# A change to a kernel

A Trainium2 kernel in raw Bass. Each change is traced through the code before it is run; then its result is given, and at the end why.

## The inputs

From the reference program:

~~~python
D_MODEL = 1024
BATCH = 1
SEQ = 256
DEPTH = 2
GRID_W = 64
CTX_LEN = 256
N_MIXERS = 4
DIFF_MIXER = 0
NA_MIXER = 1
GQA_MIXER = 2
CONV_MIXER = 3
HEAD_DIM = 64
ATTN_SCALE = HEAD_DIM ** -0.5
DIFF_HEADS = D_MODEL // (2 * HEAD_DIM)
NA_HEADS = D_MODEL // HEAD_DIM
NA_WR = 8
NA_WC = 16
NA_QC = 16
NA_KC = NA_QC + NA_WC
GQA_Q_HEADS = D_MODEL // HEAD_DIM
GQA_KV_HEADS = 4
GQA_GROUP = GQA_Q_HEADS // GQA_KV_HEADS
ROPE_THETA = 10000.0
Q_BLOCK = 128
CONV_WIDTH = 3
N_EXPERTS = 16
N_GROUPS = 4
GROUP_SIZE = N_EXPERTS // N_GROUPS
GROUP_SCORE_TOPK = 2
TOPK_GROUPS = 1
TOP_K = 2
EXPERT_FF = 512
NORM_EPS = 1e-6
NEG_INF = -1e30
kernel_name = 'hybrid_interleaved_diffusion_trunk_shared_router_moe'
_drawn_inputs = setup_inputs
def setup_inputs(seed: int = 0) -> dict:
    key = jax.random.key(seed)
    keys = iter(jax.random.split(key, 64))
    def nrm(shape, scale):
        return jax.random.normal(next(keys), shape, jnp.float32) * scale
    def gain(shape):
        return 1.0 + nrm(shape, 0.02)
    n_a, n_b, n_c, n_d = (len(range(m, DEPTH, N_MIXERS)) for m in range(N_MIXERS))
    d = D_MODEL
    fan = d ** -0.5
    return {
        'x': nrm((BATCH, SEQ, d), 1.0),
        'c': nrm((BATCH, d), 1.0),
        'ctx': nrm((BATCH, CTX_LEN, d), 1.0),
        'c_ctx': nrm((d,), 1.0),
        'ada_w': nrm((DEPTH, d, 6 * d), 0.5 * fan),
        'ada_b': nrm((DEPTH, 6 * d), 0.02),
        'norm1_g': gain((DEPTH, d)),
        'norm2_g': gain((DEPTH, d)),
        'final_norm_g': gain((d,)),
        'diff_w_qkv': nrm((n_a, d, 3 * d), fan),
        'diff_w_o': nrm((n_a, d, d), fan),
        'diff_lambda_q1': nrm((n_a, HEAD_DIM), 0.1),
        'diff_lambda_k1': nrm((n_a, HEAD_DIM), 0.1),
        'diff_lambda_q2': nrm((n_a, HEAD_DIM), 0.1),
        'diff_lambda_k2': nrm((n_a, HEAD_DIM), 0.1),
        'diff_subln_g': gain((n_a, 2 * HEAD_DIM)),
        'na_w_qkv': nrm((n_b, d, 3 * d), fan),
        'na_w_o': nrm((n_b, d, d), fan),
        'na_rpb': nrm((n_b, NA_HEADS, 2 * NA_WR - 1, 2 * NA_WC - 1), 0.1),
        'gqa_w_qkv': nrm((n_c, d, (GQA_Q_HEADS + 2 * GQA_KV_HEADS) * HEAD_DIM), fan),
        'gqa_w_o': nrm((n_c, GQA_Q_HEADS * HEAD_DIM, d), fan),
        'gqa_q_norm_g': gain((n_c, HEAD_DIM)),
        'gqa_k_norm_g': gain((n_c, HEAD_DIM)),
        'conv_w_in': nrm((n_d, d, 3 * d), fan),
        'conv_w': nrm((n_d, CONV_WIDTH, d), CONV_WIDTH ** -0.5),
        'conv_w_out': nrm((n_d, d, d), fan),
        'router_w': nrm((d, N_EXPERTS), fan),
        'router_bias': nrm((N_EXPERTS,), 0.01),
        'moe_w_gate': nrm((DEPTH, N_EXPERTS, d, EXPERT_FF), fan),
        'moe_w_up': nrm((DEPTH, N_EXPERTS, d, EXPERT_FF), fan),
        'moe_w_down': nrm((DEPTH, N_EXPERTS, EXPERT_FF, d), EXPERT_FF ** -0.5),
    }
def setup_inputs(seed=0):
    import zlib
    import numpy as np
    out = dict(_drawn_inputs(seed))
    spreads = {}
    factors = {'final_norm_g': 9.164, 'diff_subln_g': 3.757, 'na_rpb': 25.848}
    for name, (base, spread) in spreads.items():
        noise = np.random.default_rng([zlib.crc32(name.encode()), seed]).standard_normal(out[name].shape)
        drawn = base * np.exp(spread * noise) if base else spread * noise
        out[name] = jnp.asarray(drawn.astype(out[name].dtype))
    for name, factor in factors.items():
        out[name] = (out[name] * factor).astype(out[name].dtype)
    return out
~~~

## The kernel

This version passes the check below. Parts that the changes do not touch are left out, as marked.

~~~python
import math
from contextlib import ExitStack
import numpy as np
import concourse.bass as bass
from concourse import mybir
F32 = mybir.dt.float32
F32R = mybir.dt.float32r
I32 = mybir.dt.int32
ALU = mybir.AluOpType
ACT = mybir.ActivationFunctionType
X_AXIS = mybir.AxisListType.X
P = 128
D = 1024
KC = D // P
SEQ = 256
CTX = 256
LAYERS = 2
TILES = (SEQ + CTX) // P
CTX_TILES = CTX // P
GRID_W = 64
GRID_H = SEQ // GRID_W
HD = 64
SCALE = HD ** -0.5
EPS = 1e-6
DIFF_HEADS = D // (2 * HD)
NA_HEADS = D // HD
NA_WR, NA_WC = 8, 16
RPB_H, RPB_W = 2 * NA_WR - 1, 2 * NA_WC - 1
ROPE_THETA = 10000.0
LAMBDA_INIT = 0.8 - 0.6 * math.exp(-0.3 * 0)
N_EXP, N_GRP = 16, 4
GRP = N_EXP // N_GRP
FF = 512
STRIP = 512
NEG = 1e30
NO_ROW = 100000
SLOTS = 64
GROUPS = P // SLOTS
MAX_BLOCKS = N_EXP + (2 * (SEQ + CTX) - N_EXP) // SLOTS
BLK_COLS = MAX_BLOCKS + 1
LIMITS = 2 * (SEQ + CTX) // SLOTS // 2
TILES_OF = [list(range(TILES)), list(range(CTX_TILES, TILES))]
CONST_PARTS = [("ident", P), ("mirror", P), ("before", P), ("slot", SLOTS), ("half", 1), ("limit", LIMITS), ("block", BLK_COLS), ("rev_expert", N_EXP),
# ... lines 44 to 49 left out
CONST_COLS = _at
VEC_ROWS = {"c_ctx": (0, 8), "c": (8, 16), "norm1": (16, 32), "norm2": (32, 48), "subln": (48, 49)}
N_VEC = 49
def constants():
    t = np.zeros((P, CONST_COLS), np.float32)
    def put(name, a):
        lo, hi = CONST_AT[name]
        t[:, lo:hi] = a
# ... lines 58 to 83 left out
def build_trunk(nc, x, c, ctx, c_ctx, ada_w, ada_b, norm1_g, norm2_g, final_norm_g, diff_w_qkv, diff_w_o,
# ... lines 85 to 87 left out
    with ExitStack() as stack:
        def sb(name, shape, dt=F32):
            return stack.enter_context(nc.sbuf_tensor(name, shape, dt))
        def sem(name):
            return stack.enter_context(nc.semaphore(name))
        with ExitStack() as shared:
            def part(name, shape):
                return shared.enter_context(nc.sbuf_tensor(name, shape, F32R))
# ... lines 96 to 106 left out
        with nc.sbuf_tensor("expert_sets", [P, 2, 3, KC * STRIP], F32) as expert_sets:
# ... lines 108 to 115 left out
        qT = sb("qT", [P, KC, TILES * P])
        kT = sb("kT", [P, KC, TILES * P])
        bias = sb("bias", [P, NA_HEADS, 6, GRID_W])
# ... lines 119 to 128 left out
        att = sb("att", [P, 4, 8])
# ... lines 130 to 135 left out
        ps = stack.enter_context(nc.psum_tensor("ps", [P, 8, 512], F32))
        vec_rows = val[:, 1, 0:P]
        adab_rows = val[:, 2, 0:P]
        lam_in = val[:, 3, 0:4 * HD].rearrange("p (a b) -> p a b", b=HD)
        NORM_AT = {"1 of 0": 0, "sub": TILES, "2 of 0": TILES + 1, "1 of 1": 2 * TILES + 1, "2 of 1": 3 * TILES + 1}
        def norm_step(name):
            return NORM_AT[name] + 1
        def squares(name):
            return NORM_AT[name] + (name == "1 of 0")
        FG = FF // GROUPS
        DG = D // GROUPS
        blk_in = qT[:, 0, :]
        blk_inT = qT[:, 1, :].rearrange("p (k t) -> p k t", t=P)
        blk_silu = qT[:, 2, 0:FG]
        blk_act = qT[:, 3, 0:FG]
        blk_actT = qT[:, 4, 0:FG].rearrange("p (k t) -> p k t", t=P)
        blk_out = kT[:, 0, :]
        q_odd0 = bias[:].rearrange("p h r c -> p (h r c)")[:, 0:KC * TILES * P].rearrange("p (k t) -> p k t", k=KC)
        last_gate0 = [bias[:].rearrange("p h r c -> p (h r c)")[:, s * D:(s + 1) * D] for s in range(2)]
        oh_slot = kT[:, 2, :].rearrange("p (q s) -> p q s", s=SLOTS)
        oh_blk = kT[:, 3:5, :].rearrange("p a b -> p (a b)").rearrange("p (i q s) -> p i q s", i=2, s=BLK_COLS)
        above = kT[:, 4, :]
        rt = kT[:, 5:7, :].rearrange("p a b -> p (a b)").rearrange("p (i w) -> p i w", w=TILES * N_EXP)
        slot_tab = rt[:, 0, 0:2 * BLK_COLS]
        ones = kT[:, 1, 0:P]
        h_dram = [nc.dram_tensor(f"h_rows_{l}", [TILES * P, D], F32).ap() for l in range(LAYERS)]
        y_dram = [nc.dram_tensor(f"expert_rows_{l}", [2 * TILES * P, D], F32).ap() for l in range(LAYERS)]
        mod_dram = [nc.dram_tensor(f"mod_rows_{l}", [96, P], F32) for l in range(LAYERS)]
        def const(name, n=None):
            lo, hi = CONST_AT[name]
            return cst[:, lo:hi]
# ... lines 167 to 175 left out
        s_set = sem("fills_done")
# ... lines 177 to 181 left out
        s_v = sem("vector_steps")
# ... lines 183 to 202 left out
        s_qc = [sem(f"qk_turned_copied_{l}") for l in range(LAYERS)]
        s_sc = [sem(f"scores_{l}") for l in range(LAYERS)]
        s_nm = [sem(f"maxima_{l}") for l in range(LAYERS)]
        s_ex = [sem(f"exps_{l}") for l in range(LAYERS)]
# ... lines 207 to 253 left out
        QKV = [diff_w_qkv, na_w_qkv]
        WO = [diff_w_o, na_w_o]
        ADA, ADA_QKV, ADA_ATT, ATT_STEP = 12, 4, 16, 3
# ... lines 257 to 264 left out
            def add(kind, j, entry, slot=None):
                global_slot = (plan_l[-1][4] + 1) % 3 if plan_l else slot_of_next
                index[kind, j] = len(plan_l)
                plan_l.append(entry + (global_slot if slot is None else slot,))
            def add_ada(a, slot=None):
                add("ada", a, (ada_w[a // ADA], a % ADA, s_ada, a + 1), slot)
            def add_qkv(g, slot=None):
                last = max(n for n, (gg, _) in enumerate(jobs) if gg == g)
                add("qkv", g, (QKV[l][0], g, s_qm[l], last + 1), slot)
# ... lines 274 to 293 left out
        def strip(l, j):
            return ring[:, strips[l][j][4]]
        def before_in_slot(l, slot, j):
            return max((i for i in range(j) if strips[l][i][4] == slot), default=None)
        def expert_slot(l, w):
            return (strips[l][-1][4] + 1 + w) % 3
        def expert_strip(l, w, which):
            return expert_sets[:, which, expert_slot(l, w), :].rearrange("p (k n) -> p k n", n=D if w == 2 else STRIP)
        def wait_strip(eng, l, j):
            slot = strips[l][j][4]
            eng.wait_ge(s_ld[l][slot], 16 * sum(entry[4] == slot for entry in strips[l][:j + 1]))
# ... lines 305 to 309 left out
        HALF_STRIPS = 2 * (6 + 2)
        HALF_INPUTS = [4 + 2 * len(t) for t in TILES_OF]
        def split_wo(eng, l, j):
            st = at[l]["wo", j]
            for half in range(2):
                ks = slice(half * KC // 2, (half + 1) * KC // 2)
                if eng is nc.scalar:
                    wait_strip(eng, l, st)
                    eng.wait_ge(s_sc[l], len(units[l]))
                    eng.copy(wo_high[:, j, ks], strip(l, st)[:, ks]).then_inc(s_whi, 1)
                else:
                    eng.wait_ge(s_whi, HALF_STRIPS * l + 12 + 2 * j + half + 1)
                    eng.tensor_tensor(w_low[:, strips[l][st][4], ks], strip(l, st)[:, ks], wo_high[:, j, ks],
                                      ALU.subtract).then_inc(s_wlo, 1)
        def split_out(eng, l, m):
            t = TILES_OF[l][m]
            for half in range(2):
                ks, cols = slice(half * KC // 2, (half + 1) * KC // 2), slice(t * P, (t + 1) * P)
                if eng is nc.scalar:
                    eng.wait_ge(s_oc[l], 2 * m + half + 1)
                    if m >= 2:
                        eng.wait_ge(s_wm[l], 2 * (m - 1))
                    eng.copy(o_high[:, m % 2, ks], hT[:, ks, cols]).then_inc(s_xhi, 1)
                else:
                    eng.wait_ge(s_xhi, sum(HALF_INPUTS[:l]) + 4 + 2 * m + half + 1)
                    eng.tensor_tensor(x_low[:, ks, cols], hT[:, ks, cols], o_high[:, m % 2, ks],
                                      ALU.subtract).then_inc(s_xlo, 1)
        def split_weights(eng, l, p, half):
# ... lines 338 to 342 left out
            if eng is nc.scalar:
# ... lines 344 to 348 left out
                elif p > 1:
                    first = [pos[0] for pos in qkv_pos[l]].index(p - 1)
                    eng.wait_ge(s_qm[l], first)
                eng.copy(high, strip(l, st)[:, ks]).then_inc(s_whi, 1)
            else:
                eng.wait_ge(s_whi, number + 1)
                eng.tensor_tensor(w_low[:, strips[l][st][4], ks], strip(l, st)[:, ks], high,
                                  ALU.subtract).then_inc(s_wlo, 1)
        def split_inputs(eng, l, s, half):
            ks, cols = slice(half * KC // 2, (half + 1) * KC // 2), slice(s * CTX, s * CTX + (CTX, SEQ)[s])
            number = sum(HALF_INPUTS[:l]) + 2 * s + half
            if eng is nc.scalar:
                for copied in (s_heA, s_heD):
                    eng.wait_ge(copied[l], s * KC // 2 + (half + 1) * KC // 4)
                eng.copy(x_high[:, ks, cols], hT[:, ks, cols]).then_inc(s_xhi, 1)
            else:
                eng.wait_ge(s_xhi, number + 1)
                eng.tensor_tensor(x_low[:, ks, cols], hT[:, ks, cols], x_high[:, ks, cols],
                                  ALU.subtract).then_inc(s_xlo, 1)
        STREAM_BANKS = [(0, 1, 2, 3), (2, 3, 6, 7)]
        def stream_in(eng, l, s):
            for half in range(2):
                j = 2 * half + (eng is nc.vector)
                eng.wait_ge(s_ht[l][s], j + 1)
                for c in range(2):
# ... lines 374 to 377 left out
                    if eng is nc.scalar:
                        eng.activation(dst, src, ACT.Identity, bias=shift, scale=scale).then_inc(s_heA[l], 1)
                    else:
                        eng.tensor_scalar(dst, src, scale, shift, ALU.mult, ALU.add).then_inc(s_heD[l], 1)
# ... lines 382 to 397 left out
        N_QK = [sum(i is not None for i in qk_index[l]) for l in range(LAYERS)]
        units = [[(t, h) for t in TILES_OF[0] for h in range(DIFF_HEADS)],
                 [(t, h) for t in TILES_OF[1] for h in range(NA_HEADS)]]
        def mod_banks(a):
            return (6, 7) if a < ADA_ATT else (6, 6)
        def mod_part(a):
            return bias[:].rearrange("p h r c -> p (h r c)")[:, KC * TILES * P:KC * TILES * P + STRIP]
        def key_tiles(t):
            return CTX_TILES if t < CTX_TILES else TILES
        NT = [len(t) for t in TILES_OF]
        HALF = D // 2
        VECTOR_LOADS = 7
        LATE_LOADS = 6
        block = stack.enter_context(nc.Block())
        @block.sync
        def _(sp):
            def small(dst, src):
                sp.dma_start(dst, src).then_inc(s_small, 16)
# ... lines 416 to 422 left out
            def load_strip(l, j):
                src, g, _, _, slot = strips[l][j]
                last = before_in_slot(l, slot, j)
                if last is not None:
                    _, _, used, value, _ = strips[l][last]
                    sp.wait_ge(used, value)
                sp.dma_start(strip(l, j), src.rearrange("(k p) n -> p k n", p=P)[:, :, g * STRIP:(g + 1) * STRIP]) \
                    .then_inc(s_ld[l][slot], 16)
            for j in range(2):
                load_strip(0, j)
            sp.dma_start(resid[:, 0:CTX_TILES], ctx.rearrange("a (t p) d -> p (a t) d", p=P)).then_inc(s_x, 16)
            sp.dma_start(resid[:, CTX_TILES:TILES], x.rearrange("a (t p) d -> p (a t) d", p=P)).then_inc(s_x, 16)
            load_strip(0, 2)
            for i, v in enumerate((diff_lambda_q1, diff_lambda_k1, diff_lambda_q2, diff_lambda_k2)):
                sp.dma_start(lam_in[:, i, :], v.broadcast_to([P, HD])).then_inc(s_late, 16)
            sp.dma_start(rbias[:], router_bias.partition_broadcast(P)).then_inc(s_late, 16)
            sp.dma_start(rw[:], router_w.rearrange("(k p) e -> p k e", p=P)).then_inc(s_late, 16)
            def load_rows(l, targets):
                for dst, piece, s in targets:
                    src = bass.AP(mod_dram[l], (piece * KC * 2 + s) * P, [[0, P], [2 * P, KC], [1, P]])
                    sp.dma_start(dst.rearrange("p (k n) -> p k n", n=P), src).then_inc(s_rows, 16)
# ... lines 444 to 453 left out
            def store_h(l, tiles):
                for n in tiles:
                    sp.wait_ge(s_h[l], n + 1)
                    sp.dma_start(h_dram[l][n * P:(n + 1) * P, :], tokm[:, TILES_OF[l][n]]).then_inc(s_hst[l], 16)
            def expert_weights(l, w, e, which):
                w_dram = (moe_w_gate, moe_w_up, moe_w_down)[w][l].rearrange("e (k p) n -> e p k n", p=P)
                sp.dma_start(expert_strip(l, w, which), w_dram[bass.ds(e, 1)].rearrange("a p k n -> p (a k) n")) \
                    .then_inc(m_wl[l][w], 16)
            def first_expert(l, ws):
                for w in ws:
                    _, _, used, value, _ = strips[l][before_in_slot(l, expert_slot(l, w), len(strips[l]))]
                    sp.wait_ge(used, value)
                    expert_weights(l, w, 0, 1)
# ... lines 467 to 491 left out
            def load_expert_rows(l, n):
                sp.wait_ge(m_sc[l], n * 16 + 32)
                for m, t in enumerate(TILES_OF[l]):
                    if m >= 2:
                        sp.wait_ge(s_cb[l], m - 1)
                    for k in range(2):
                        src = y_dram[l][k * TILES * P + m * P:k * TILES * P + (m + 1) * P, :]
                        sp.dma_start(val[:, 2 * (m % 2) + k], src).then_inc(s_yl[l][m % 2], 16)
            sp.wait_ge(s_modR, 2)
            sp.dma_start(mod_dram[1].ap(), mod_rows[:]).then_inc(s_modD, 16)
            sp.wait_ge(s_sc[0], len(units[0]))
            load_rows(0, [(last_gate0[s], 5, s) for s in range(2)])
            first_expert(0, (0,))
# ... lines 505 to 514 left out
            for par in range(2):
                for h in range(NA_HEADS):
                    src = bass.AP(na_rpb.tensor, h * RPB_H * RPB_W + (NA_WR - 1 - 2 - par) * RPB_W + NA_WC - GRID_W,
                                  [[1, GRID_W], [RPB_W, 6], [1, GRID_W]])
                    sp.dma_start(bias[par * GRID_W:(par + 1) * GRID_W, h], src).then_inc(s_bias, 16)
            for j in range(3, len(strips[1])):
                load_strip(1, j)
# ... lines 522 to 535 left out
        def _(pool):
            def in_turn():
                pool.sem_inc(s_turn, 1)
            fills = [0]
            def fill(dst, value):
                fills[0] += 1
                pool.memset(dst, value).then_inc(s_set, 1)
                pool.wait_ge(s_set, fills[0])
            fill(cond[:], 0.0)
            fill(qT[HD:P], 0.0)
            fill(q_odd0[0:HD], 0.0)
            for l in range(LAYERS):
                pool.wait_ge(s_wm[l], 2 * NT[l])
                fill(ones, 1.0)
                h_rows = h_dram[l][0:NT[l] * P].rearrange("n (g f) -> (n g) f", g=GROUPS)
                made = y_dram[l].rearrange("n (g f) -> (n g) f", g=GROUPS)
                pool.memset(blk_in, 0.0).then_inc(m_ix[l], 1)
                pool.wait_ge(m_ix[l], 1)
                pool.wait_ge(s_idx[l], 1)
                n = pool.value_load(plan[0:1, N_EXP:], min_val=1, max_val=MAX_BLOCKS)
# ... lines 556 to 589 left out
                in_turn()
                pool.indirect_dma_start(made, bass.IndirectOffsetOnAxis(ap=scatter_idx[:], axis=0), blk_out, None,
                                        bounds_check=last_made, oob_is_err=False).then_inc(m_sc[l], 16)
                if l == 0:
                    pool.wait_ge(m_dn[0], n + 1)
                    pool.wait_ge(m_xt[0], n + 1)
                    pool.wait_ge(m_xc[0], n + 1)
                    pool.wait_ge(m_ga[0], n * 16 + 16)
                    in_turn()
                    fill(qT[0:HD, :, 0:CTX], 0.0)
                    fill(qT[HD:P, :, CTX:], 0.0)
                    pool.wait_ge(s_small, 16 * VECTOR_LOADS)
                    pool.wait_ge(s_bias, 16 * 2 * NA_HEADS)
                    table = bias[:].rearrange("p h r c -> p (h r) c")
                    valid = const("valid").unsqueeze(1).to_broadcast([P, NA_HEADS * 6, GRID_W])
                    invalid = const("invalid").unsqueeze(1).to_broadcast([P, NA_HEADS * 6, GRID_W])
                    pool.tensor_tensor(table, table, valid, ALU.mult).then_inc(s_bias_done, 1)
                    pool.wait_ge(s_bias_done, 1)
                    pool.tensor_tensor(table, table, invalid, ALU.add).then_inc(s_bias_done, 1)
        @block.scalar
        def _(act):
            def square_rows(t, src, dst):
                act.activation(dst, src, ACT.Square, accum_out=stat[:, 0, t:t + 1]).then_inc(s_sq, 1)
            act.wait_ge(s_vec, 1)
            act.wait_ge(s_set, 1)
            for s in range(2):
                act.activation(cond[:, :, s], vec[:, 8 * s:8 * s + 8], ACT.Silu).then_inc(s_cond, 1)
            def copy_mod(a):
                act.wait_ge(s_ada, a + 1)
                if a >= 1:
                    act.wait_ge(s_adt, a)
                act.copy(mod_part(a), ps[:, mod_banks(a)[0]]).then_inc(s_adc, 1)
            def norm1(l, t):
                square_rows(t, resid[:, t], tokm[:, t])
                act.wait_ge(s_ms, norm_step(f"1 of {l}") + t)
                act.activation(stat[:, 2, t:t + 1], stat[:, 1, t:t + 1], ACT.Sqrt).then_inc(s_rt, 1)
            def weigh_first(l, m):
                act.wait_ge(s_yl[l][m % 2], 32 * (m // 2 + 1))
                y1 = val[:, 2 * (m % 2)]
                act.activation(y1, y1, ACT.Copy, scale=wts[:, 0, m:m + 1]).then_inc(s_w1[l], 1)
# ... lines 630 to 636 left out
            for l in range(LAYERS):
# ... lines 638 to 646 left out
                else:
                    for m in range(CTX_TILES, TILES):
                        weigh_first(0, m)
                    for t in range(CTX_TILES, TILES):
                        act.wait_ge(s_cb[0], t + 1)
                        norm1(1, t)
                def copy_turned(m, g, t):
                    act.wait_ge(s_qt[l], m + 1)
                    src = ps[:, 4 + m % 2].rearrange("p (k t) -> p k t", t=P)
                    kk = slice(4 * (g % 2), 4 * (g % 2) + 4)
                    if g >= 2:
                        act.copy(kT[:, kk, t * P:(t + 1) * P], src).then_inc(s_qc[l], 1)
                        return
                    if l == 1 and m == N_QK[1] - 4:
                        act.wait_ge(s_set, 6)
                    act.copy(qT[0:HD, kk, t * P:(t + 1) * P], src[0:HD])
                    odd, t0 = (q_odd0, t) if l == 0 else (qT, t - CTX_TILES)
                    act.copy(odd[HD:P, kk, t0 * P:(t0 + 1) * P], src[HD:P]).then_inc(s_qc[l], 1)
                last = None
                for n, (g, t) in enumerate(qkv_jobs[l]):
                    pos, job, is_last = qkv_pos[l][n]
                    if l == 1 and n == CTX_TILES:
                        stream_in(act, 1, 1)
                    if pos < 5 and job == (2 if pos == 0 else 1):
                        split_weights(act, l, pos + 1, 0)
                    if pos < 5 and is_last:
                        split_weights(act, l, pos + 1, 1)
                    if qkv_copy[l][n][0] == "act":
# ... lines 675 to 691 left out
                if l == 0:
                    def exps(u):
                        t, h = units[0][u]
                        nk = key_tiles(t) * P
                        act.wait_ge(s_nm[0], u + 1)
                        if u >= 3:
                            act.wait_ge(s_pt[0], u - 2)
                        for cc in range(2):
                            act.activation(hT[:, 2 * (u % 3) + cc, 0:nk], ps[:, 2 * (u % 2) + cc, 0:nk], ACT.Exp,
                                           bias=att[:, u % 3, cc:cc + 1],
                                           accum_out=att[:, u % 3, 4 + cc:5 + cc]).then_inc(s_ex[0], 1)
                    def copy_probs(u):
                        t, h = units[0][u]
                        nk = key_tiles(t) * P
                        act.wait_ge(s_pt[0], u + 1)
                        if u >= 2:
                            act.wait_ge(s_pv[0], u - 1)
                        act.copy(hT[:, 6 + u % 2, 0:nk], ps[:, (4, 7)[u % 2], 0:nk]).then_inc(s_pc[0], 1)
                    def copy_out(u):
                        t, h = units[0][u]
                        act.wait_ge(s_pv[0], u + 1)
                        act.activation(ps[:, 5, 2 * HD:4 * HD], ps[:, 5, 0:2 * HD], ACT.Square,
                                       accum_out=stat[:, 0, 8 * t + h:8 * t + h + 1]).then_inc(s_hs, 1)
                        act.copy(tokm[:, t, h * 2 * HD:(h + 1) * 2 * HD], ps[:, 5, 0:2 * HD]).then_inc(s_oe[0], 1)
                    U = len(units[0])
                    for u in range(U + 3):
# ... lines 718 to 727 left out
                else:
                    def copy_probs1(u):
                        act.wait_ge(s_pt[1], u + 1)
                        if u >= 2:
                            act.wait_ge(s_pv[1], u - 1)
                        act.copy(hT[:, 4 + u % 2], ps[:, (4, 7)[u % 2]]).then_inc(s_pc[1], 1)
                    U = len(units[1])
                    for u, (t, h) in enumerate(units[1]):
# ... lines 736 to 738 left out
                        act.activation(hT[:, u % 4], ps[:, u % 4], ACT.Exp, bias=att[:, u % 4, 0:1],
                                       accum_out=att[:, u % 4, 2:3]).then_inc(s_ex[1], 1)
                        if u >= 2:
                            copy_probs1(u - 2)
                    copy_probs1(U - 2)
                    copy_probs1(U - 1)
                def turned_out(m):
                    t = TILES_OF[l][m]
                    if l == 0 and m == 0:
                        act.wait_ge(s_lam, 3)
                    for hf in range(2):
                        act.wait_ge(s_ot[l], 2 * m + hf + 1)
                        dst = hT[:, 4 * hf:4 * hf + 4, t * P:(t + 1) * P]
                        src = ps[:, 4 + hf].rearrange("p (k t) -> p k t", t=P)
                        if l == 0:
                            act.activation(dst, src, ACT.Copy, scale=subln[:, 0:1]).then_inc(s_oc[l], 1)
                        else:
                            act.copy(dst, src).then_inc(s_oc[l], 1)
                def norm2(m):
                    t = TILES_OF[l][m]
                    act.wait_ge(s_we[l], 2 * m + 2)
                    act.wait_ge(s_ot[l], 2 * m + 2)
                    square_rows(t, resid[:, t], tokm[:, t])
                    act.wait_ge(s_ms, norm_step(f"2 of {l}") + m)
                    act.activation(stat[:, 2, t:t + 1], stat[:, 1, t:t + 1], ACT.Sqrt).then_inc(s_rt, 1)
                def turned_h(m):
                    t = TILES_OF[l][m]
                    act.wait_ge(s_h2t[l], 2 * m + 1)
                    act.copy(hT[:, 0:4, t * P:(t + 1) * P],
                             ps[:, 2].rearrange("p (k t) -> p k t", t=P)).then_inc(s_h2A[l], 1)
# ... lines 769 to 785 left out
                def block_inT():
                    act.copy(blk_inT, ps[:, 2].rearrange("p (k t) -> p k t", t=P)).then_inc(m_xc[l], 1)
                act.wait_ge(m_xt[l], 1)
                block_inT()
# ... lines 790 to 810 left out
        def _(dve):
            steps = [0]
            def step(ins):
                steps[0] += 1
                ins.then_inc(s_v, 1)
                dve.wait_ge(s_v, steps[0])
            def sync(ins, s, counts={}):
                counts[s.name] = counts.get(s.name, 0) + 1
                ins.then_inc(s, 1)
                dve.wait_ge(s, counts[s.name])
# ... lines 821 to 825 left out
            def mean_square(dst, src, n):
                return ts(dst, src, 1.0 / n, EPS, ALU.mult, ALU.add)
            def sum_mod(a):
                dve.wait_ge(s_adt, a + 1)
                part = ps[:, mod_banks(a)[1]].rearrange("p (c q s) -> p c s q", q=4, s=32)[:, :, 0:2, :]
                j = a % ADA
                sync(dve.tensor_reduce(mod[:, a // ADA, 4 * j:4 * j + 4], part, X_AXIS, ALU.add), s_adr)
            def modulation(l, first, last):
                cols = slice(first * KC, last * KC)
                b = adab[:, 48 * l + first * KC:48 * l + last * KC].unsqueeze(2).to_broadcast([P, (last - first) * KC, 2])
                step(tt(mod[:, l, cols], mod[:, l, cols], b, ALU.add))
                for piece, gain in ((1, 16), (4, 32)):
                    if first <= piece < last:
                        g = vec[:, gain + 8 * l:gain + 8 * l + 8].unsqueeze(2).to_broadcast([P, KC, 2])
                        m = mod[:, l, piece * KC:(piece + 1) * KC]
                        step(stt(m, m, 1.0, g, ALU.add, ALU.mult))
                dve.sem_inc(s_mod, 1)
            def modulation_rows(l):
                dve.wait_ge(s_modT, l + 1)
                if l == 1:
                    dve.wait_ge(s_modD, 16)
                dve.tensor_copy(mod_rows[:], ps[0:96, 6, 0:P]).then_inc(s_modR, 1)
            def norm1(l, t):
                dve.wait_ge(s_sq, squares(f"1 of {l}") + t)
                sync(mean_square(stat[:, 1, t:t + 1], stat[:, 0, t:t + 1], D), s_ms)
                dve.wait_ge(s_rt, norm_step(f"1 of {l}") + t)
                step(dve.reciprocal(stat[:, 3, t:t + 1], stat[:, 2, t:t + 1]))
                ts(tokm[:, t], resid[:, t], stat[:, 3, t:t + 1], None, ALU.mult).then_inc(s_xn[l], 1)
            def row(l, piece, t):
                s = int(t >= CTX_TILES)
                if l == 0 and piece == 3:
                    return last_gate0[s]
                return rows[:, 2 * piece + s if l == 0 else piece]
            def add_experts(l, m):
                t = TILES_OF[l][m]
                dve.wait_ge(s_w1[l], m + 1)
                y1, y2 = val[:, 2 * (m % 2)], val[:, 2 * (m % 2) + 1]
                step(stt(y1, y2, wts[:, 1, m:m + 1], y1, ALU.mult, ALU.add))
                step(tt(y1, y1, row(l, 3, t), ALU.mult))
                sync(tt(resid[:, t], resid[:, t], y1, ALU.add), s_cb[l])
            for l in range(LAYERS):
# ... lines 867 to 924 left out
                if l == 0:
                    sum_mod(ADA_ATT - 1)
                    def maxima(u):
                        t, h = units[0][u]
                        nk = key_tiles(t) * P
                        dve.wait_ge(s_sc[0], u + 1)
                        if u >= 3:
                            dve.wait_ge(s_ex[0], 2 * (u - 2))
                        dve.tensor_reduce(att[:, u % 3, 0:2], ps[:, 2 * (u % 2):2 * (u % 2) + 2, 0:nk], X_AXIS, ALU.max,
                                          negate=True).then_inc(s_nm[0], 1)
                    def probs(u):
                        t, h = units[0][u]
                        nk = key_tiles(t) * P
                        a = att[:, u % 3]
                        dve.wait_ge(s_ex[0], 2 * u + 2)
                        step(dve.reciprocal(a[:, 6:8], a[:, 4:6]))
                        p0, p1 = hT[:, 2 * (u % 3), 0:nk], hT[:, 2 * (u % 3) + 1, 0:nk]
                        step(ts(p1, p1, a[:, 7:8], lam[:, 5:6], ALU.mult, ALU.mult))
                        stt(p0, p0, a[:, 6:7], p1, ALU.mult, ALU.add).then_inc(s_pr, 1)
                    U = len(units[0])
# ... lines 945 to 956 left out
                    dve.wait_ge(s_oe[0], U)
                    sync(mean_square(stat[:, 1], stat[:, 0], 2 * HD), s_ms)
                    dve.wait_ge(s_rt, norm_step("sub"))
                    step(dve.reciprocal(stat[:, 3], stat[:, 2]))
                    def normalise_heads(m):
                        o = tokm[:, m].rearrange("p (h d) -> p h d", d=2 * HD)
                        r = stat[:, 3, 8 * m:8 * m + 8].unsqueeze(2).to_broadcast([P, DIFF_HEADS, 2 * HD])
                        tt(o, o, r, ALU.mult).then_inc(s_on, 1)
                    normalise_heads(0)
                else:
                    dve.wait_ge(s_bias_done, 2)
                    def scale_out(u):
                        t, h = units[1][u]
                        step(dve.reciprocal(att[:, u % 4, 3:4], att[:, u % 4, 2:3]))
                        dve.wait_ge(s_pv[1], u + 1)
                        ts(tokm[:, t, h * HD:(h + 1) * HD], ps[:, 5 + u % 2, 0:HD], att[:, u % 4, 3:4], None,
                           ALU.mult).then_inc(s_oe[1], 1)
                    for u, (t, h) in enumerate(units[1]):
                        a = att[:, u % 4]
                        lo = 2 - 2 * (t - CTX_TILES)
                        dve.wait_ge(s_sc[1], u + 1)
                        loc = ps[:, u % 4, CTX:CTX + SEQ]
                        step(tt(loc, loc, bias[:, h, lo:lo + GRID_H].rearrange("p r c -> p (r c)"), ALU.add))
                        dve.tensor_reduce(a[:, 0:1], ps[:, u % 4], X_AXIS, ALU.max, negate=True).then_inc(s_nm[1], 1)
                        if u >= 3:
                            scale_out(u - 3)
                    for u in range(len(units[1]) - 3, len(units[1])):
                        scale_out(u)
                split_wo(dve, l, 0)
# ... lines 986 to 996 left out
                def add_out(m, hf):
                    t = TILES_OF[l][m]
                    j = 2 * m + hf
                    cols = slice(hf * HALF, (hf + 1) * HALF)
                    dve.wait_ge(s_wm[l], j + 1)
                    step(tt(val[:, 0, cols], ps[:, j % 2], row(l, 0, t)[:, cols], ALU.mult))
                    sync(tt(resid[:, t, cols], resid[:, t, cols], val[:, 0, cols], ALU.add), s_we[l])
                def norm2(m):
                    t = TILES_OF[l][m]
                    dve.wait_ge(s_sq, squares(f"2 of {l}") + m)
                    sync(mean_square(stat[:, 1, t:t + 1], stat[:, 0, t:t + 1], D), s_ms)
                    dve.wait_ge(s_rt, norm_step(f"2 of {l}") + m)
                    step(dve.reciprocal(stat[:, 3, t:t + 1], stat[:, 2, t:t + 1]))
                    step(stt(tokm[:, t], resid[:, t], stat[:, 3, t:t + 1], row(l, 2, t), ALU.mult, ALU.mult))
                    sync(tt(tokm[:, t], tokm[:, t], row(l, 1, t), ALU.add), s_h[l])
                def turned_h(m):
                    t = TILES_OF[l][m]
                    dve.wait_ge(s_h2t[l], 2 * m + 2)
                    dve.tensor_copy(hT[:, 4:8, t * P:(t + 1) * P],
                                    ps[:, 3].rearrange("p (k t) -> p k t", t=P)).then_inc(s_h2D[l], 1)
# ... lines 1017 to 1025 left out
                def r3(i, a=nt, b=N_EXP, off=0):
                    return rt[:, i, off:off + a * b].rearrange("p (a b) -> p a b", b=b)
# ... lines 1028 to 1042 left out
                def first_best(dst, src, rev, a, b, tmp):
                    mx = rt[:, 15, 0:a]
                    step(dve.tensor_reduce(mx, src, X_AXIS, ALU.max))
                    step(tt(tmp, src, mx.unsqueeze(2).to_broadcast([P, a, b]), ALU.is_equal))
                    step(tt(tmp, tmp, rev.unsqueeze(1).to_broadcast([P, a, b]), ALU.mult))
                    step(dve.tensor_reduce(mx, tmp, X_AXIS, ALU.max))
                    step(tt(dst, tmp, mx.unsqueeze(2).to_broadcast([P, a, b]), ALU.is_equal))
# ... lines 1050 to 1067 left out
                def count_limits(dst, src, first, op):
                    last = NT[l] * P // SLOTS
                    c, b = src.shape[-1], last - first
                    lim = cst[:, limits + first:limits + last].unsqueeze(1).to_broadcast([P, c, b])
                    tmp = above[:, 0:c * b].rearrange("p (a b) -> p a b", b=b)
                    step(tt(tmp, src.unsqueeze(2).to_broadcast([P, c, b]), lim, op))
                    step(dve.tensor_reduce(dst, tmp, X_AXIS, ALU.add))
# ... lines 1075 to 1087 left out
                Q = 2 * nt
# ... lines 1089 to 1135 left out
        def _(pe):
            def turn(dst, src, rows_n=P):
                return pe.transpose(dst, src, ident[0:rows_n, 0:rows_n])
            def turn_mirrored(dst, src):
                return pe.matmul(dst, src, const("mirror"), start=True, stop=True)
# ... lines 1141 to 1144 left out
            pe.wait_ge(s_v, 2)
            pe.wait_ge(s_set, 1)
            def mod_products(a):
                wait_strip(pe, 0, at[0]["ada", a])
                if a >= 1:
                    pe.wait_ge(s_adc, a)
                    pe.wait_ge(s_adr, a)
                if a == ADA:
                    pe.wait_ge(s_modR, 1)
                for k in range(KC):
                    q = 32 * (k % 4)
                    mm = pe.matmul(ps[q:q + 32, mod_banks(a)[0], :], cond[:, k, :], strip(0, at[0]["ada", a])[:, k, :],
                                   start=(k < 4), stop=(k >= 4), skip_group_check=True)
                mm.then_inc(s_ada, 1)
            def mod_turn(a):
                pe.wait_ge(s_adc, a + 1)
                for k in range(4):
                    mm = turn(ps[:, mod_banks(a)[1], k * P:(k + 1) * P], mod_part(a)[:, k * P:(k + 1) * P])
                mm.then_inc(s_adt, 1)
            def modulation_rows(l):
                pe.wait_ge(s_mod, l + 2)
                turn(ps[0:96, 6, 0:P], mod[:, l].rearrange("p j s -> p (j s)")).then_inc(s_modT, 1)
# ... lines 1167 to 1169 left out
            for l in range(LAYERS):
                def turn_stream(s):
                    pe.wait_ge(s_xn[l], CTX_TILES * (s + 1))
                    if s == 1:
                        for copied in (s_heA, s_heD):
# ... lines 1175 to 1183 left out
                def turn_qk(n):
                    m = qk_index[l][n]
                    _, copied, value = qkv_copy[l][n]
                    pe.wait_ge(copied, value)
                    if m >= 2:
                        pe.wait_ge(s_qc[l], m - 1)
                    mirrored = l == 1 and qkv_jobs[l][n][0] < 2
                    for k in range(4):
                        mm = (turn_mirrored if mirrored else turn)(ps[:, 4 + m % 2, k * P:(k + 1) * P],
                                  tokm[:, 0, (m % 2) * STRIP + k * P:(m % 2) * STRIP + (k + 1) * P])
                    mm.then_inc(s_qt[l], 1)
                for n, (g, t) in enumerate(qkv_jobs[l]):
# ... lines 1196 to 1208 left out
                    for k in range(KC):
                        half = k // (KC // 2)
                        if k % (KC // 2) == 0:
                            if pos == 0:
                                pe.wait_ge(s_xlo, sum(HALF_INPUTS[:l]) + 2 * (t // CTX_TILES) + half + 1)
                            if job == 0:
                                pe.wait_ge(s_wlo, half_strip + half + 1)
# ... lines 1216 to 1233 left out
                                modulation_rows(0)
                            mod_products(a)
                        else:
                            mod_turn(a)
                if qk_index[l][-1] is not None:
                    turn_qk(len(qkv_jobs[l]) - 1)
                pe.wait_ge(s_qc[l], N_QK[l])
                for _, copied, value in qkv_copy[l][-2:]:
                    pe.wait_ge(copied, value)
                pe.wait_ge(s_set, (3, 6)[l])
                if l == 0:
                    def scores(u):
                        t, h = units[0][u]
                        nk = key_tiles(t) * P
                        if u >= 2:
                            pe.wait_ge(s_ex[0], 2 * (u - 1))
                        for cc in range(2):
                            mm = pe.matmul(ps[:, 2 * (u % 2) + cc, 0:nk], (qT, q_odd0)[cc][:, h, t * P:(t + 1) * P],
                                           kT[:, h, 0:nk], start=True, stop=True)
                        mm.then_inc(s_sc[0], 1)
                    def turn_probs(u):
                        t, h = units[0][u]
                        pe.wait_ge(s_pr, u + 1)
                        if u >= 2:
                            pe.wait_ge(s_pc[0], u - 1)
                        for k in range(key_tiles(t)):
                            mm = turn(ps[:, (4, 7)[u % 2], k * P:(k + 1) * P], hT[:, 2 * (u % 3), k * P:(k + 1) * P])
                        mm.then_inc(s_pt[0], 1)
                    def attend(u):
                        t, h = units[0][u]
                        nk = key_tiles(t)
                        pe.wait_ge(s_pc[0], u + 1)
                        if u >= 1:
                            pe.wait_ge(s_oe[0], u)
                        for k in range(nk):
                            mm = pe.matmul(ps[:, 5, 0:2 * HD], hT[:, 6 + u % 2, k * P:(k + 1) * P],
                                           val[:, k, h * 2 * HD:(h + 1) * 2 * HD], start=(k == 0), stop=(k == nk - 1))
                        mm.then_inc(s_pv[0], 1)
                    U = len(units[0])
                    for u in range(U + 3):
                        if u < U:
                            scores(u)
                        if u % ATT_STEP == 0 and u // ATT_STEP < 2 * ADA - ADA_ATT:
                            mod_products(ADA_ATT + u // ATT_STEP)
                        if 2 <= u < U + 2:
                            turn_probs(u - 2)
                        if u >= 3:
                            attend(u - 3)
                        if u % ATT_STEP == 1 and u // ATT_STEP < 2 * ADA - ADA_ATT:
                            a = ADA_ATT + u // ATT_STEP
                            mod_turn(a)
                            if a == 2 * ADA - 1:
                                modulation_rows(1)
                else:
                    def scores1(u):
                        t, h = units[1][u]
                        if u >= 4:
                            pe.wait_ge(s_ex[1], u - 3)
                        t0 = t - CTX_TILES * (h % 2)
                        pe.matmul(ps[:, u % 4], qT[:, h // 2, t0 * P:(t0 + 1) * P], kT[:, h // 2, :],
                                  start=True, stop=True).then_inc(s_sc[1], 1)
                    def turn_probs1(u):
                        pe.wait_ge(s_ex[1], u + 1)
                        if u >= 2:
                            pe.wait_ge(s_pc[1], u - 1)
                        for k in range(TILES):
                            mm = turn(ps[:, (4, 7)[u % 2], k * P:(k + 1) * P], hT[:, u % 4, k * P:(k + 1) * P])
                        mm.then_inc(s_pt[1], 1)
                    def attend1(u):
                        t, h = units[1][u]
                        pe.wait_ge(s_pc[1], u + 1)
                        if u >= 2:
                            pe.wait_ge(s_oe[1], u - 1)
                        for k in range(TILES):
                            mm = pe.matmul(ps[:, 5 + u % 2, 0:HD], hT[:, 4 + u % 2, k * P:(k + 1) * P],
                                           val[:, k, h * HD:(h + 1) * HD], start=(k == 0), stop=(k == TILES - 1))
                        mm.then_inc(s_pv[1], 1)
                    U = len(units[1])
                    for u in range(U + 3):
                        if u < U:
                            scores1(u)
                        if 2 <= u < U + 2:
                            turn_probs1(u - 2)
                        if u >= 3:
                            attend1(u - 3)
                def turn_out(m):
                    t = TILES_OF[l][m]
                    if l == 0:
                        pe.wait_ge(s_on, m + 1)
                    elif m == 0:
                        pe.wait_ge(s_oe[1], len(units[1]))
                    for hf in range(2):
                        if m >= 1:
# ... lines 1327 to 1349 left out
                def logits(m):
                    t = TILES_OF[l][m]
                    pe.wait_ge(s_h[l], m + 1)
                    for hf in range(2):
                        if m >= 1:
                            pe.wait_ge((s_h2A, s_h2D)[hf][l], m)
                        for k in range(4):
                            mm = turn(ps[:, 2 + hf, k * P:(k + 1) * P], tokm[:, t, (4 * hf + k) * P:(4 * hf + k + 1) * P])
                        mm.then_inc(s_h2t[l], 1)
                    pe.wait_ge(s_h2A[l], m + 1)
                    pe.wait_ge(s_h2D[l], m + 1)
                    if l == 0 and m == 0:
                        pe.wait_ge(s_late, 16 * LATE_LOADS)
                        pe.wait_ge(s_modR, 2)
                    for k in range(KC):
                        mm = pe.matmul(ps[:, 6, m * N_EXP:(m + 1) * N_EXP], hT[:, k, t * P:(t + 1) * P], rw[:, k, :],
                                       start=(k == 0), stop=(k == KC - 1))
                    mm.then_inc(s_lg[l], 1)
                turn_out(0)
                for m in range(NT[l]):
                    if m + 1 < NT[l]:
                        turn_out(m + 1)
                    project_out(m)
                    if m >= 1:
                        logits(m - 1)
                logits(NT[l] - 1)
                pe.wait_ge(s_set, (4, 7)[l])
                pe.wait_ge(s_oc[l], 2 * NT[l])
                pe.wait_ge(s_ch[l], 1)
                nt = NT[l]
                w = nt * N_EXP
                both = rt[:, 10:12, :].rearrange("p i w -> p (i w)")
                pe.matmul(ps[:, 4, 0:w + N_EXP], const("before"), both[:, 0:w + N_EXP], start=True, stop=False)
                for j in range(nt):
                    later = both[:, j * N_EXP:(j + 1) * N_EXP].unsqueeze(1).to_broadcast([P, nt - j, N_EXP])
                    mm = pe.matmul(ps[:, 4, (j + 1) * N_EXP:w + N_EXP].rearrange("p (a b) -> p a b", b=N_EXP), ones, later,
# ... lines 1386 to 1388 left out
                for q in range(2 * nt):
                    for g in range(GROUPS):
                        mm = pe.matmul(ps[g * SLOTS:(g + 1) * SLOTS, 4, P:P + 2 * BLK_COLS].rearrange("p (i s) -> p i s", i=2),
                                       oh_slot[:, q], oh_blk[:, :, q], start=(q == 0), stop=(q == 2 * nt - 1),
                                       skip_group_check=True)
                mm.then_inc(s_tab[l], 1)
                def turn_block(gathered):
                    pe.wait_ge(m_ga[l], gathered)
                    for k in range(DG // P):
                        mm = turn(ps[:, 2, k * P:(k + 1) * P], blk_in[:, k * P:(k + 1) * P])
                    mm.then_inc(m_xt[l], 1)
                def block_products(bank, n_out, lhs_T, n_chunks, weights):
                    for k in range(n_chunks):
                        g_in, c = k // (n_chunks // GROUPS), k % (n_chunks // GROUPS)
                        for g in range(GROUPS):
                            mm = pe.matmul(ps[g * SLOTS:(g + 1) * SLOTS, bank, 0:n_out],
                                           lhs_T[:, c, g_in * SLOTS:(g_in + 1) * SLOTS],
                                           weights[:, k, g * n_out:(g + 1) * n_out],
                                           start=(k == 0), stop=(k == n_chunks - 1), skip_group_check=True)
                    return mm
# ... lines 1409 to 1438 left out
_INS = ["x", "c", "ctx", "c_ctx", "ada_w", "ada_b", "norm1_g", "norm2_g", "final_norm_g", "diff_w_qkv", "diff_w_o",
        "diff_lambda_q1", "diff_lambda_k1", "diff_lambda_q2", "diff_lambda_k2", "diff_subln_g",
        "na_w_qkv", "na_w_o", "na_rpb", "router_w", "router_bias", "moe_w_gate", "moe_w_up", "moe_w_down"]
def kernel(**inputs):
# ... lines 1443 to 1446 left out
    for name in _INS + ["consts"]:
        a = constants() if name == "consts" else np.ascontiguousarray(inputs[name])
        arrays[f"in_{name}_dram"] = a
        args.append(nc.dram_tensor(f"in_{name}_dram", a.shape, mybir.dt.from_np(a.dtype), kind="ExternalInput").ap())
    out = nc.dram_tensor("out_dram", (1, SEQ, D), F32, kind="ExternalOutput").ap()
# ... lines 1452 to 1455 left out
~~~

## The check

Each version is built for the chip and then run in the instruction-level simulator with its race detector on. The run must end, and the outputs must be finite and agree with the reference within bounds. A version can fail by a data race, a semaphore race, a deadlock, NaN or inf, wrong values, a read of memory that it has not written, or a refusal by the build. The simulator fills memory that was never written with NaN and refuses most reads of bytes that still belong to an earlier tile. The race detector takes semaphore waits and drains, with what follows from them, as order. Queue order serves between TensorE's matmuls and transposes, except in the row-tile case below; on another engine it does not order a compute instruction's write after an earlier compute instruction's read, whatever the distance. It also counts as data races, when nothing orders them, two engines on one PSUM bank and 32-partition quadrant, reads included; two matmuls from different row tiles of one tiling mode into one bank and quadrant; and two Pool instructions in which different Q7 cores both read or both write the same 16 partitions, the cores being counted from each operand's start partition. A wait on an engine's compute instruction covers its earlier compute instructions. Most reads of SBUF or PSUM bytes last written under another tensor's name are refused, padding included.

## Change 1, to the kernel above

~~~diff
--- before.py
+++ after.py
@@ -150,7 +150,6 @@
         blk_act = qT[:, 3, 0:FG]
         blk_actT = qT[:, 4, 0:FG].rearrange("p (k t) -> p k t", t=P)
         blk_out = kT[:, 0, :]
-        q_odd0 = bias[:].rearrange("p h r c -> p (h r c)")[:, 0:KC * TILES * P].rearrange("p (k t) -> p k t", k=KC)
         last_gate0 = [bias[:].rearrange("p h r c -> p (h r c)")[:, s * D:(s + 1) * D] for s in range(2)]
         oh_slot = kT[:, 2, :].rearrange("p (q s) -> p q s", s=SLOTS)
         oh_blk = kT[:, 3:5, :].rearrange("p a b -> p (a b)").rearrange("p (i q s) -> p i q s", i=2, s=BLK_COLS)
@@ -542,8 +541,6 @@
                 pool.memset(dst, value).then_inc(s_set, 1)
                 pool.wait_ge(s_set, fills[0])
             fill(cond[:], 0.0)
-            fill(qT[HD:P], 0.0)
-            fill(q_odd0[0:HD], 0.0)
             for l in range(LAYERS):
                 pool.wait_ge(s_wm[l], 2 * NT[l])
                 fill(ones, 1.0)
@@ -596,8 +593,6 @@
                     pool.wait_ge(m_xc[0], n + 1)
                     pool.wait_ge(m_ga[0], n * 16 + 16)
                     in_turn()
-                    fill(qT[0:HD, :, 0:CTX], 0.0)
-                    fill(qT[HD:P, :, CTX:], 0.0)
                     pool.wait_ge(s_small, 16 * VECTOR_LOADS)
                     pool.wait_ge(s_bias, 16 * 2 * NA_HEADS)
                     table = bias[:].rearrange("p h r c -> p (h r) c")
@@ -657,11 +652,7 @@
                     if g >= 2:
                         act.copy(kT[:, kk, t * P:(t + 1) * P], src).then_inc(s_qc[l], 1)
                         return
-                    if l == 1 and m == N_QK[1] - 4:
-                        act.wait_ge(s_set, 6)
-                    act.copy(qT[0:HD, kk, t * P:(t + 1) * P], src[0:HD])
-                    odd, t0 = (q_odd0, t) if l == 0 else (qT, t - CTX_TILES)
-                    act.copy(odd[HD:P, kk, t0 * P:(t0 + 1) * P], src[HD:P]).then_inc(s_qc[l], 1)
+                    act.copy(qT[:, kk, t * P:(t + 1) * P], src).then_inc(s_qc[l], 1)
                 last = None
                 for n, (g, t) in enumerate(qkv_jobs[l]):
                     pos, job, is_last = qkv_pos[l][n]
@@ -967,6 +958,7 @@
                     dve.wait_ge(s_bias_done, 2)
                     def scale_out(u):
                         t, h = units[1][u]
+                        dve.wait_ge(s_ex[1], u + 1)
                         step(dve.reciprocal(att[:, u % 4, 3:4], att[:, u % 4, 2:3]))
                         dve.wait_ge(s_pv[1], u + 1)
                         ts(tokm[:, t, h * HD:(h + 1) * HD], ps[:, 5 + u % 2, 0:HD], att[:, u % 4, 3:4], None,
@@ -1240,7 +1232,6 @@
                 pe.wait_ge(s_qc[l], N_QK[l])
                 for _, copied, value in qkv_copy[l][-2:]:
                     pe.wait_ge(copied, value)
-                pe.wait_ge(s_set, (3, 6)[l])
                 if l == 0:
                     def scores(u):
                         t, h = units[0][u]
@@ -1248,8 +1239,9 @@
                         if u >= 2:
                             pe.wait_ge(s_ex[0], 2 * (u - 1))
                         for cc in range(2):
-                            mm = pe.matmul(ps[:, 2 * (u % 2) + cc, 0:nk], (qT, q_odd0)[cc][:, h, t * P:(t + 1) * P],
-                                           kT[:, h, 0:nk], start=True, stop=True)
+                            dims = slice(cc * HD, (cc + 1) * HD)
+                            mm = pe.matmul(ps[:, 2 * (u % 2) + cc, 0:nk], qT[dims, h, t * P:(t + 1) * P],
+                                           kT[dims, h, 0:nk], start=True, stop=True)
                         mm.then_inc(s_sc[0], 1)
                     def turn_probs(u):
                         t, h = units[0][u]
@@ -1285,13 +1277,14 @@
                             if a == 2 * ADA - 1:
                                 modulation_rows(1)
                 else:
-                    def scores1(u):
-                        t, h = units[1][u]
-                        if u >= 4:
-                            pe.wait_ge(s_ex[1], u - 3)
-                        t0 = t - CTX_TILES * (h % 2)
-                        pe.matmul(ps[:, u % 4], qT[:, h // 2, t0 * P:(t0 + 1) * P], kT[:, h // 2, :],
-                                  start=True, stop=True).then_inc(s_sc[1], 1)
+                    def scores1(pair):
+                        if pair >= 4:
+                            pe.wait_ge(s_ex[1], pair - 2)
+                        for u in (pair, pair + 1):
+                            t, h = units[1][u]
+                            dims = slice(h % 2 * HD, (h % 2 + 1) * HD)
+                            pe.matmul(ps[:, u % 4], qT[dims, h // 2, t * P:(t + 1) * P], kT[dims, h // 2, :],
+                                      start=True, stop=True).then_inc(s_sc[1], 1)
                     def turn_probs1(u):
                         pe.wait_ge(s_ex[1], u + 1)
                         if u >= 2:
@@ -1310,7 +1303,7 @@
                         mm.then_inc(s_pv[1], 1)
                     U = len(units[1])
                     for u in range(U + 3):
-                        if u < U:
+                        if u < U and u % 2 == 0:
                             scores1(u)
                         if 2 <= u < U + 2:
                             turn_probs1(u - 2)
@@ -1373,7 +1366,7 @@
                     if m >= 1:
                         logits(m - 1)
                 logits(NT[l] - 1)
-                pe.wait_ge(s_set, (4, 7)[l])
+                pe.wait_ge(s_set, l + 2)
                 pe.wait_ge(s_oc[l], 2 * NT[l])
                 pe.wait_ge(s_ch[l], 1)
                 nt = NT[l]
~~~

### Trace

1. The hunks, in order:
   - `q_odd0` (a view of `bias`, columns 0 to 4095) is deleted.
   - Pool loses `fill(qT[HD:P])` and `fill(q_odd0[0:HD])`, two increments of `s_set`.
   - Pool loses two more fills of `qT` in the `l == 0` tail. Its waits on `m_dn`, `m_xt`, `m_xc` and `m_ga` stay.
   - ACT `copy_turned` loses the wait `s_set >= 6` and writes `qT[:, kk, t*P:(t+1)*P]` in one copy.
   - DVE `scale_out` gains `wait_ge(s_ex[1], u + 1)`.
   - PE loses the wait `s_set >= (3, 6)[l]` before attention.
   - `scores` slices `qT` and `kT` by 64-partition halves into banks 0 to 3.
   - `scores1` issues two units per call, at even `u`, with a wait of `pair - 2`.
   - The wait on `s_set` before routing becomes `l + 2`.

2. Fill counts. The printed fills are now `cond` (1), `ones` in layer 0 (2) and `ones` in layer 1 (3). The new wait gives 2 and 3. ACT and PE wait for 1 at the start, which is `cond`. No printed wait asks for more than 3, so nothing hangs here. The old 4 and 7 agree: 1 + 2 + 1, then 2 + 1 more.

3. `q_odd0` and `bias`. The only readers were `scores` and the copy, both rewritten. `last_gate0` is written by DMA before use. `mod_part` starts at column 4096 and is written by `copy_mod`. The attention table is loaded for all 16 heads, 6 rows, 64 columns and both partition halves before Pool's multiply waits `s_bias >= 16 * 2 * NA_HEADS`. No reader depended on the removed zeros.

4. Contents of `qT`. Layer 0: groups 0 and 1 write chunks 0-3 and 4-7 for each tile, all 128 partitions. The old product contracted a half padded with zeros against all of `kT`; the new one contracts 64 partitions with 64, the same sum. Layer 1: the old `t - CTX_TILES` for odd heads and `N_QK[1] - 4` (two groups by two tiles, last four) fit q tiles 2 and 3. `scores1` reads only `t` in `TILES_OF[1]`, columns 256-511, which those copies write. The mirrored turn has features on output partitions and permutes only tokens, so halves still mean heads. Copy shapes are [128, 4, 128] on both sides.

5. Does the lost `s_set >= 6` on ACT expose layer 0's expert buffers in `qT`? The layer 1 copies touch columns 256-511. `blk_silu`, `blk_act` and `blk_actT` lie in columns 0-255 of their chunks, disjoint. `blk_in` covers chunk 0 fully: it is written by gathers and read by `turn_block`, which waits `m_ga`. ACT's copy waits `s_qt[1] >= m + 1`, a PE instruction behind all of layer 0's turns, so both writer and reader are ordered.

6. `blk_inT` fills chunk 1 fully, written by ACT's `block_inT`, perhaps once more than PE reads it. Is the later ACT copy ordered after that write? `weigh_first` on ACT increments `s_w1[0]`, DVE waits for it in `add_experts` and increments `s_cb[0]`, and ACT waits `s_cb[0]` before `norm1(1, t)`. A wait on a later ACT instruction covers the earlier one, so a semaphore path closes it. PE's reads of `blk_inT` precede `s_qt[1]`.

7. Layer 0 also reuses `qT` after attention. Pool's memset of `blk_in` waits `s_wm[l] >= 2 * NT[l]`, behind the score matmuls on PE, which waited `s_qc[l] >= N_QK[l]`. Both old reads and writes are covered. `project_out` is partly left out, but it runs on PE after attention.

8. Operand legality. `qT[dims, h, ...]` and `kT[dims, h, ...]` both start at partition 0 or 64 with 64 rows, giving row tiles at 0 and 64. The Trainium skill's "TensorE: Matmul & The Clock Gate" requires the row position to match the operands' start partitions, at 0/32/64/96; that holds. Outputs are at most 512 fp32, one bank, from partition 0.

9. Row tiles in one bank. The Trainium skill's "PSUM — Partial Sum Buffer" warns that two row tiles of one mode writing one bank and quadrant collide. Layer 0: `cc = 0` writes banks 0 and 2, `cc = 1` banks 1 and 3. Unit 2 returns to bank 0 with the same row tile, after `s_ex[0] >= 2`. Layer 1: 16 heads per tile make `h % 2 == u % 2`; units 0, 1, 2, 3 use banks 0, 1, 2, 3 with rows 0, 64, 0, 64; unit 17 (`h = 1`) is bank 1, row 64. No bank sees both tiles. Each score is a single `start=True, stop=True` matmul, so no accumulation spans them.

10. One increment serves two layer 0 matmuls: `mm.then_inc(s_sc[0], 1)` sits on `cc = 1`. The same TensorE page states that matmuls complete in program order even when tiled, so `cc = 0` is covered.

11. Bank reuse in `scores1`. Pair 4 waits `s_ex[1] >= 2`: units 0 and 1 exponentiated, the last readers of banks 0 and 1. Pair 16 waits 14, covering units 12 and 13. Pair 30 waits 28, covering 26 and 27. DVE's add and maximum precede each exp through `s_nm[1]`. Pairs 0 and 2 need no reuse wait; their banks follow the unchanged waits on `qkv_copy[l][-2:]`.

12. Does earlier score issue break `att`? Maximum for unit 5 writes slot 1, read by exp(1) as bias; `s_sc[1] >= 6` implies `s_ex[1] >= 2`. Closed. Previously, DVE's reciprocal for unit 0 at iteration 3 was covered because score 3 was issued after `turn_probs1(0)`. Score 3 now issues at PE iteration 2, before that turn, so the cover is gone; the new `dve.wait_ge(s_ex[1], u + 1)` replaces it exactly. Exp(4) overwrites the sum in slot 0 only after `s_nm[1] >= 5`, and DVE's reciprocal for unit 0 was stepped in iteration 3.

13. Reciprocal for unit 4 writes `att[:, 0, 3:4]`, read by unit 0's scaling. DVE has since waited on later DVE instructions through `step`, which covers the earlier read. Probabilities: exp(4) writes `hT[:, 0]`; ACT's iteration 3 ran `copy_probs1(1)`, waiting `s_pt[1] >= 2`, so turn 0 is done even without the omitted lines.

14. Can the pairing deadlock? At PE iteration 4, exp(1) is needed; DVE reaches its maximum without `scale_out`, and ACT needs no copy first. `attend1(1)` in that iteration needs `copy_probs1(1)`, after exp(3), whose score was issued at iteration 2. At iteration 5, `attend1(2)` needs copy 2, after exp(4) and so maximum 4, after `scale_out(0)`, needing `s_pv[1] >= 1` from iteration 3. For pair 30: exp(27) needs maximum 27, after `scale_out(23)`, needing `attend1(23)` from iteration 26. At the tail, `scale_out(31)` needs exp(31) and `attend1(31)` at iteration 34, with no score left to issue. Every dependence points backwards.

15. PE's lost `s_set` wait guarded only the removed zero fills. `kT` and `qT` are ordered by `s_qc[l] >= N_QK[l]`. `bias` is ordered for DVE by `s_bias_done >= 2`. `ones` is filled after `s_wm[l]` and read after the `l + 2` wait.

16. Weighing: no fault appears in the printed lines. The riskiest new access is DVE's reciprocal of the exp sum under paired scores, closed by `dve.wait_ge(s_ex[1], u + 1)`; next come the row-tiled writes, closed by bank parity equal to head parity. The forecast is a pass, with residual risk in the omitted lines.

Verdict before the run: it passes the check (chance of passing: 89 in 100).

### Result

The version passed the check. It also gave the right result on a Trainium2 chip.

## Why change 1 passed

A near version failed with a data race:

~~~text
RaceCondition: Single-core race (core 0)
READ(att) without proper synchronization with prior op WRITE(att) which is Activation instruction #405, but this READ is only synchronized with Activation instructions through #404.
Prior Instruction I-1505 : ACT Activation wait:S[maxima_1]>=1 out=[dt.float32@hT_set:[[4096, 128], [1, 512]], dt.float32@att_set+2:[[32, 128], [1, 1]]] in=[dt.float32@ps_set:[[4096, 128], [1, 512]], dt.float32@att_set:[[32, 128], [1, 1]], 1, 0] func=ActivationFunctionType.Exp  update:S[exps_1]++1
Current Instruction I-2715 : DVE Reciprocal out=[dt.float32@att_set+3:[[32, 128], [1, 1]]] in=[dt.float32@att_set+2:[[32, 128], [1, 1]]]  update:S[vector_steps]++1
~~~

From that version to this one:

~~~diff
--- before.py
+++ after.py
@@ -959,4 +959,5 @@
                     def scale_out(u):
                         t, h = units[1][u]
+                        dve.wait_ge(s_ex[1], u + 1)
                         step(dve.reciprocal(att[:, u % 4, 3:4], att[:, u % 4, 2:3]))
                         dve.wait_ge(s_pv[1], u + 1)
~~~

The weak point is DVE's first read of an exp sum, `dve.reciprocal(att[:, u % 4, 3:4], att[:, u % 4, 2:3])` in `scale_out(0)`. It runs when DVE has waited only for `s_sc[1] >= 4`. In the kernel before the change, PE issued score 3 after `turn_probs1(0)`, whose `pe.wait_ge(s_ex[1], u + 1)` had waited for exp 0. The score semaphore therefore carried that order.

Now `scores1(2)` issues units 2 and 3 before that turn, and pairs below 4 wait for no exp. The added `dve.wait_ge(s_ex[1], u + 1)` orders the read directly.

The near version lacks only this line. Its message names the pair: the ACT Exp waiting `maxima_1>=1`, which is unit 0, writes `att_set+2`, and the DVE Reciprocal reads it.

Later units had cover even there: `scale_out(u - 1)` waits `s_pv[1] >= u`, and that matmul follows `turn_probs1(u)` on PE, which waits `s_ex[1] >= u + 1`.

The deciding rule, that only semaphore waits and drains with what follows from them order two engines, comes from the statement of the check. The TensorE page adds that matmuls complete in program order. Paired row tiles stay legal because bank parity equals head parity.

The trace in hindsight. The forecast was right. Step 12 decided it: it found that score 3 moved ahead of `turn_probs1(0)` and that the new `s_ex[1]` wait restores the lost order, which is the near version's race. Step 3 has one slip: it calls the copy a reader of `q_odd0`, but `copy_turned` only wrote it, and `scores` was the only reader. Its conclusion stands. Recounted values hold: fills 1, 2, 3; pair 4 waits 2, pair 16 waits 14, pair 30 waits 28; unit 17 uses bank 1 with row 64. Steps 5 and 6 rest partly on the left-out expert block loops, and step 7 on `project_out`. The pass settles the doubt about omitted lines for the checker, and the chip run gave the right result.

To carry over. When matmuls are issued earlier in pairs, check every consumer on another engine that relied on the matmul's semaphore to imply a wait PE made between them, above all on the first trips, where reuse waits are skipped.
